# A change to a kernel

A Trainium2 kernel in raw Bass. Each change is traced through the code before it is run; then its result is given, and at the end why.

## The inputs

From the reference program:

~~~python
D_MODEL = 1024
BATCH = 1
SEQ = 256
DEPTH = 1
RET_HEADS = 4
RET_QK_DIM = 128
RET_V_DIM = 256
RET_CHUNK = 128
RET_QK_W = RET_HEADS * RET_QK_DIM
RET_V_W = RET_HEADS * RET_V_DIM
NA_HEADS = 8
NA_HEAD_DIM = 64
NA_W = NA_HEADS * NA_HEAD_DIM
GRID_W = 64
NA_WIN_ROWS = 8
NA_WIN_COLS = 16
NA_Q_BLOCK_COLS = 16
NA_K_BLOCK_COLS = 32
NA_REL_ROWS = 2 * NA_WIN_ROWS - 1
NA_REL_COLS = 2 * NA_WIN_COLS - 1
D_FF = 2816
RMS_EPS = 1e-6
ROPE_BASE = 10000.0
NEG_INF = -1e30
MIX_SPLITS = (RET_QK_W, RET_QK_W, RET_V_W, RET_V_W, NA_W, NA_W, NA_W, D_MODEL, D_MODEL)
MIX_IN_W = sum(MIX_SPLITS)
DEPTH_2 = 2
N_MIXERS = 2
N_MOBA_LAYERS = (DEPTH_2 + 1) // 2
N_DIFF_LAYERS = DEPTH_2 // 2
MOBA_HEAD_DIM = 64
MOBA_HEADS = D_MODEL // MOBA_HEAD_DIM
MOBA_BLOCK = 256
MOBA_TOPK = 3
MOBA_Q_CHUNK = 16
DIFF_HEAD_DIM = 64
DIFF_HEADS = D_MODEL // (2 * DIFF_HEAD_DIM)
DIFF_Q_BLOCK = 128
D_FF_2 = 4 * D_MODEL
ROPE_THETA = 500000.0
MOBA_ROT = MOBA_HEAD_DIM // 4
LN_EPS = 1e-5
def setup_inputs(seed=0):
    out = dict(first_inputs(seed))
    for name, value in second_inputs(seed + 1).items():
        if name != "x":
            out[name + "_2"] = value
    return out
def setup_inputs(seed=0):
    import zlib
    import numpy as np
    out = dict(_drawn_inputs(seed))
    spreads = {}
    factors = {'na_rel_bias': 8.0,
     'ffn2_post_norm': 3.357,
     'diff_lam_q1_2': 5.783,
     'diff_lam_k1_2': 4.168,
     'diff_lam_k2_2': 3.695,
     'diff_subln_g_2': 8.0}
    for name, (base, spread) in spreads.items():
        noise = np.random.default_rng([zlib.crc32(name.encode()), seed]).standard_normal(out[name].shape)
        drawn = base * np.exp(spread * noise) if base else spread * noise
        out[name] = __import__('jax').numpy.asarray(drawn.astype(out[name].dtype))
    for name, factor in factors.items():
        out[name] = (out[name] * factor).astype(out[name].dtype)
    return out
~~~

## The kernel

This version passes the check below. Parts that the changes do not touch are left out, as marked.

~~~python
from contextlib import ExitStack
import math
import numpy as np
import concourse.bass as bass
from concourse import mybir
ALU = mybir.AluOpType
ACT = mybir.ActivationFunctionType
AX = mybir.AxisListType
F32 = mybir.dt.float32
F32R = mybir.dt.float32r
U32 = mybir.dt.uint32
I32 = mybir.dt.int32
P = 128
# ... lines 14 to 17 left out
BANK = 512
# ... lines 19 to 27 left out
UNIT = 2048
RING = 6
AHEAD = 4
# ... lines 31 to 69 left out
BY_UNIT = (S_MIX, S_MOBA, S_DIFF)
ROOTED = (S_MOBA, S_MLP1, S_DIFF, S_MLP2)
PARTS_BEFORE = {S_FFN1: 0, S_MIX: 3, S_FFN2: 5, S_MOBA: 8, S_MLP1: 10, S_DIFF: 13, S_MLP2: 15}
OUT_BANK = {S_FFN1: 0, S_MIX: 4, S_FFN2: 0, S_MOBA: 4, S_MLP1: 0, S_DIFF: 4, S_MLP2: 0}
def quarter_bank(b, t, h):
# ... lines 75 to 80 stand in the diff
    return quarter(b, t, h) if b else 2 * h + t + 1
def by_pairs(b, t, h):
    return h == 0 and (1 <= b and t == 0 or b > S_MOBA)
def pair_no(b, t):
    return b if b <= S_MOBA else 2 * b + t - S_MOBA - 1
def quarter_buffer(b, t, h):
    return h if b else t
C_F1, C_MIX, C_F2, C_C, C_LNG, C_LNB = 0, 8, 16, 24, 32, 64
# ... lines 89 to 105 left out
def ring_slot(u):
    return u % RING
def landed(u):
    return 32 * (u // RING + 1)
class Steps:
    def __init__(self, sem):
        self.sem, self.n = sem, 0
    def inc(self, ins):
        ins.then_inc(self.sem, 1)
        self.n += 1
    def wait(self, eng):
        eng.wait_ge(self.sem, self.n)
def two_blocks_kernel(nc, d, out):
    with ExitStack() as ctx:
        def sb(name, shape, dt=F32):
            return ctx.enter_context(nc.sbuf_tensor(name, shape, dt))
        def sem(name):
            return ctx.enter_context(nc.semaphore(name))
# ... lines 124 to 126 left out
        w_raw = sb("w_raw", [P, RING, UNIT])
        lo_w = at("lo_w", [P, RING, UNIT], w_base)
        hi_w = sb("hi_w", [P, RING, UNIT], F32R)
        x = sb("x", [P, NT, D])
        xT_both = sb("xT", [P, KD, 2, SEQ], F32R)
        xT_hi, xT_lo = xT_both[:, :, 0, :], xT_both[:, :, 1, :]
# ... lines 133 to 147 left out
        vec_cols = sb("vec_cols", [P, 96])
# ... lines 149 to 175 left out
        ps = ctx.enter_context(nc.psum_tensor("ps", [P, 8 * BANK], F32))
        def bank(b, n=1):
            return ps[:, b * BANK:(b + n) * BANK]
        def part(off, n, t=None):
# ... lines 180 to 224 left out
        ada_mlp = part(4096, 2 * UNIT)
# ... lines 226 to 228 left out
        w_landed = [sem(f"w_landed{i}") for i in range(RING)]
        w_hi, w_lo, w_used = sem("w_hi"), sem("w_lo"), sem("w_used")
# ... lines 231 to 238 left out
        xT_done, xT_out, xT_lo_done = sem("xT_done"), sem("xT_out"), sem("xT_lo_done")
# ... lines 240 to 248 left out
        mod_landed = [sem("mod_landed0"), sem("mod_landed1")]
        mod_step = sem("mod_step")
        piece_done, mod_sums = sem("piece_done"), sem("mod_sums")
        vec_step, pool_step = sem("vec_step"), sem("pool_step")
# ... lines 253 to 259 stand in the diff
        exponent_done, decay_done = sem("exponent_done"), sem("decay_done")
        ret_s, ret_p, ret_y, ret_sq, ret_out = (sem("ret_" + n) for n in ("scores", "probs", "sums", "squares", "out"))
        gate_rg, gated, half_merged, merged = sem("gate_rg"), sem("gated"), sem("half_merged"), sem("merged")
        rel_zero, rel_in, rel_out, bias_in, bias_done = (
            sem(n) for n in ("rel_zero", "rel_in", "rel_out", "bias_in", "bias_done"))
# ... lines 265 to 281 left out
        def out_part(s, t, n):
            return bank(OUT_BANK[s] + 2 * t + n)
        def tile(t):
            return slice(t * P, (t + 1) * P)
        def half_cols(h):
            return slice(h * BANK, (h + 1) * BANK)
        @block.sync
        def _(sp):
# ... lines 290 to 292 left out
            def unit(u, src, k):
                slot_free(u)
                dst = w_raw[:, ring_slot(u), :].rearrange("p (k n) -> p k n", k=k)
                sp.dma_start(dst, src).then_inc(w_landed[ring_slot(u)], 32)
            def swiglu_in(u, w, i, half):
                slot_free(u)
                dst = w_raw[:, ring_slot(u), :].rearrange("p (k g f) -> p k g f", k=4, g=2)
                for g in range(2):
                    src = w[:, 4 * half:4 * half + 4, g, i * FF_B:(i + 1) * FF_B]
                    sp.dma_start(dst[:, :, g, :], src).then_inc(w_landed[ring_slot(u)], 16)
            def swiglu(u0, w_in, w_out):
                w_in = w_in.rearrange("(k p) (g f) -> p k g f", p=P, g=2)
                w_out = w_out.rearrange("(b k p) n -> p b k n", p=P, k=2)
                def out_unit(u, i):
                    slot_free(u)
                    dst = w_raw[:, ring_slot(u), :].rearrange("p (k n) -> p k n", k=2)
                    src = w_out[:, i:i + 1, :, :].rearrange("p b k n -> p (b k) n")
                    sp.dma_start(dst, src).then_inc(w_landed[ring_slot(u)], 32)
# ... lines 311 to 359 left out
            def first_half(w, half):
                dst = w_raw[:, 0, :].rearrange("p (k g f) -> p k g f", k=4, g=2)
                w = w.rearrange("(k p) (g f) -> p k g f", p=P, g=2)
                for g in range(2):
                    sp.dma_start(dst[:, 2 * half:2 * half + 2, g, :], w[:, 2 * half:2 * half + 2, g, 0:FF_B])\
                        .then_inc(w_landed[0] if half else first_landed, 16)
# ... lines 366 to 400 left out
        def _(pe):
            def low_ready(u):
                pe.wait_ge(w_lo, u + 1)
# ... lines 404 to 407 left out
            def in_unit(u, lhs, c0, banks, first, last, ch=None, part=False, tiles=range(NT)):
                low_ready(u)
                rhi = hi_w[:, ring_slot(u), :].rearrange("p (k n) -> p k n", k=4)
                rlo = lo_w[:, ring_slot(u), :].rearrange("p (k n) -> p k n", k=4)
                for t in tiles:
                    for k in range(4):
                        c = c0 + k
                        if t == 0 and ch is not None:
                            pe.wait_ge(ch_lo, ch + c + 1)
                        mm = three(bank(banks[t]), lhs[0][:, c, tile(t)], lhs[1][:, c, tile(t)], rhi[:, k, :],
                                   rlo[:, k, :], first and k == 0, last and k == 3)
# ... lines 419 to 422 left out
            def down_part(u, h, c0, t, n, first, last):
                rhi = hi_w[:, ring_slot(u), :].rearrange("p (k n) -> p k n", k=2)
                rlo = lo_w[:, ring_slot(u), :].rearrange("p (k n) -> p k n", k=2)
                for k in range(2):
                    mm = three(bank(2 * t + n), h[0][:, h[2] + c0 + k, tile(t)], h[1][:, h[2] + c0 + k, tile(t)],
                               rhi[:, k, half_cols(n)], rlo[:, k, half_cols(n)], first and k == 0, last and k == 1)
                return mm
            def down_unit(u, h, c0, first):
                low_ready(u)
                for t in range(NT):
                    for n in range(2):
                        mm = down_part(u, h, c0, t, n, first, False)
                mm.then_inc(w_used, 1)
            def down_tail(s, units, last_T, src, lo_done=hidT_lo):
                (u, h, c0, b), rest = units[0], units[1:]
                low_ready(u)
                pe.wait_ge(lo_done, b + 1)
                for n in range(2):
                    down_part(u, h, c0, 0, n, False, False)
# ... lines 442 to 446 left out
                for (u, h, c0, b), n in order:
                    low_ready(u)
                    pe.wait_ge(lo_done, b + 1)
                    mm = down_part(u, h, c0, 0, n, False, u == units[-1][0])
                    if u == units[-1][0]:
                        mm.then_inc(part_done, 1)
                for u, h, c0, b in units:
                    mm = down_part(u, h, c0, 1, 0, False, u == units[-1][0])
                mm.then_inc(part_done, 1)
                for i, (u, h, c0, b) in enumerate(units):
                    down_part(u, h, c0, 1, 1, False, u == units[-1][0]).then_inc(w_used, 1)
# ... lines 458 to 461 left out
            def x_quarter_T(b, t, h, src):
                if b == 0:
                    pe.wait_ge(ld_x[t], 16)
                elif b - 1 in RMS_STAGES:
                    pe.wait_ge(x_quarter, quarter(b - 1, t, h))
# ... lines 467 to 478 stand in the diff
                    pe.wait_ge(xT_lo_pair, pair_no(b, t))
                elif u == 0 and t == 0:
                    pe.wait_ge(first_x, 1)
                else:
                    pe.wait_ge(xT_lo_done, entry_quarter(b, t, half))
# ... lines 484 to 491 stand in the diff
                    if by_pairs(b, t, half) and k == 2:
                        pe.wait_ge(xT_lo_done, entry_quarter(b, t, half))
                    mm = three(bank(4 + 2 * block + t), xT_hi[:, 4 * half + k, tile(t)], xT_lo[:, 4 * half + k, tile(t)],
                               rhi[:, k, :], rlo[:, k, :], half == 0 and k == 0, half == 1 and k == 3)
# ... lines 496 to 523 left out
            def quadrant_sums(first, n, b):
                pe.wait_ge(piece_done, first + n)
                pe.matmul(ps[:, b * BANK:b * BANK + 16 * n], quad[:, :], piece_sums[:, 16 * first:16 * (first + n)],
# ... lines 527 to 532 left out
            xT = (xT_hi, xT_lo)
# ... lines 534 to 562 left out
            def mlp(s, u0, b0, t0):
                def up_turned(j):
# ... lines 565 to 569 left out
                    low_ready(u)
                    whi = hi_w[:, ring_slot(u), :].rearrange("p (k f) -> p k f", k=KD)
                    wlo = lo_w[:, ring_slot(u), :].rearrange("p (k f) -> p k f", k=KD)
                    for f in range(2):
                        dst, cols = bank(pair + f), slice(f * P, (f + 1) * P)
                        for k in range(KD):
                            both = xT_both[:, k, :, :].rearrange("p s n -> p (s n)")
                            if k > 0:
                                pe.matmul(dst[:, 0:SEQ], wlo[:, k, cols], xT_hi[:, k, :], start=False, stop=False)
                            mm = pe.matmul(dst, whi[:, k, cols], both, start=k == 0, stop=k == KD - 1)
                            if k == 0:
                                pe.matmul(dst[:, 0:SEQ], wlo[:, k, cols], xT_hi[:, k, :], start=False, stop=False)
# ... lines 582 to 609 left out
            def idle_products(n):
                for _ in range(n):
                    pe.matmul(ps[:, 3 * BANK:3 * BANK + SEQ], piece_acc[:, 0, 0:P], piece_acc[:, 0, SEQ:2 * SEQ],
                              start=True, stop=True)
            pe.wait_ge(still_zero, 1)
            idle_products(6)
            pe.wait_ge(ld_ident, 16)
            pe.wait_ge(ld_vec, VEC_LOADS)
            pe.transpose(ps[:, 2 * BANK:2 * BANK + 32], vec_rows[0:32, :], ident[0:32, 0:32]).then_inc(vecT, 1)
            x_quarter_T(0, 0, 0, x)
# ... lines 620 to 625 stand in the diff
            swiglu(S_FFN1, U_FFN1, B_FFN1, None)
            entry(U_MIX, S_MIX, x)
            def ret_scores(h):
                pe.wait_ge(headT_out, 3)
                if h >= 2:
# ... lines 631 to 649 left out
            def na_scores_of(pair):
# ... lines 651 to 654 left out
                for e in range(2):
                    row = slice(NA_D * e, NA_D * e + NA_D)
# ... lines 657 to 736 left out
            def attention(s, u0, pb, hb, ab, ch_o, diff):
# ... lines 738 to 744 left out
                def scores(c):
# ... lines 746 to 748 left out
                    for e in range(2):
                        row = slice(HD * e, HD * e + HD)
# ... lines 751 to 864 left out
        def _(act):
            def split_hi(u):
                if u >= N_UNITS:
                    return
                act.wait_ge(w_landed[ring_slot(u)], landed(u))
                act.activation(hi_w[:, ring_slot(u), :], w_raw[:, ring_slot(u), :], ACT.Copy).then_inc(w_hi, 1)
            def chunk_his(first, n, off, dst, dst0, scale=None):
                for k in range(n):
                    act.wait_ge(chunksT, first + (k | 1) + 1 - (CH_RET + KD if first >= CH_DIFF_O else CH_RET))
                    src = ps[:, off(k):off(k) + SEQ]
                    act.activation(dst[:, dst0 + k, :], src, ACT.Copy,
                                   scale=1.0 if scale is None else scale[:, k:k + 1]).then_inc(ch_act, 1)
            def quarter_out(b, t, h, scale, offset=None):
                n = entry_quarter(b, t, h)
                act.wait_ge(xT_done, n)
                if n > 2:
                    act.wait_ge(xT_lo_done, n - 2)
# ... lines 882 to 891 left out
                ins.then_inc(xT_out, 1)
# ... lines 893 to 895 left out
            def normalise(s, t):
                act.wait_ge(shift_done, 2 * (s - S_MOBA) + t + 1)
                for h in range(2):
                    z = zt[:, t, half_cols(h)]
                    act.activation(z, z, ACT.Identity, scale=rstd[:, t:t + 1], bias=shift[:, t:t + 1])\
# ... lines 901 to 908 left out
            def after_rms(s, next_unit, scale, offset=None):
# ... lines 910 to 912 left out
                split_hi(next_unit + 2)
                out_squares(s, 1, 0)
                quarter_out(b, 0, 0, scale, offset)
                quarter_out(b, 0, 1, scale, offset)
# ... lines 917 to 919 left out
                quarter_out(b, 1, 0, scale, offset)
                quarter_out(b, 1, 1, scale, offset)
                if offset is None:
                    x_squares(s, 1)
                split_hi(next_unit + 3)
            def after_ln(s, next_unit):
                b = s + 1
                scale, offset = aff_a[:, b - S_MOBA, :], aff_b[:, b - S_MOBA, :]
                root_of(s, 0)
                normalise(s, 0)
                quarter_out(b, 0, 0, scale, offset)
                quarter_out(b, 0, 1, scale, offset)
                root_of(s, 1)
                normalise(s, 1)
                quarter_out(b, 1, 0, scale, offset)
                quarter_out(b, 1, 1, scale, offset)
                split_hi(next_unit + 3)
            def small_vectors():
                act.wait_ge(small_in, 2)
                act.activation(dk[:, 1, :], dk[:, 0, :], ACT.Exp, scale=-1.0).then_inc(small_exp, 1)
                act.activation(lam[:, 2:4], lam[:, 0:2], ACT.Exp).then_inc(small_exp, 1)
            def swiglu(u0, b0, n, between=None):
                def activation(b, i):
                    act.wait_ge(w_used, u0 + 2 if i == 0 else u0 + 3 * i + 1 + (i == N_FF - 1) * -1)
                    if i >= 1:
                        act.wait_ge(hid_done, b)
                    for t in range(NT):
                        pair = 4 + 2 * (i % 2)
                        ins = act.activation(act_s[:, t, 0:FF_B], ps[:, (pair + t) * BANK:(pair + t) * BANK + FF_B],
                                             ACT.Silu, scale=rstd_x[:, t:t + 1])
                    ins.then_inc(act_done, 1)
                def hidden_hi(b, i):
                    act.wait_ge(hidT, b + 1)
                    off = (4 + 2 * (i % 2)) * BANK
                    hi, _, c0 = ffn_hT[i % 3]
                    act.activation(hi[:, c0:c0 + 2, :], ps[:, off:off + 2 * SEQ].rearrange("p (c n) -> p c n", c=2),
                                   ACT.Copy).then_inc(hidT_hi, 1)
                if u0 == U_FFN1:
                    act.wait_ge(rstd_x_done, n)
                    activation(b0, 0)
                    split_hi(u0 + LEAD + 1)
                else:
                    split_hi(u0 + LEAD + 1)
# ... lines 963 to 965 left out
                for i in range(N_FF - 2):
                    u, b = u0 + 2 + 3 * i, b0 + i
                    split_hi(u + LEAD)
                    hidden_hi(b, i)
                    split_hi(u + LEAD + 1)
                    activation(b + 1, i + 1)
                    split_hi(u + LEAD + 2)
# ... lines 973 to 975 left out
                split_hi(next_unit - 1)
# ... lines 977 to 979 left out
                split_hi(next_unit)
                split_hi(next_unit + 1)
            def mlp(u0, b0, t0):
                def activation(b, i):
                    act.wait_ge(w_used, u0 + 2 if i == 0 else u0 + 4 * i)
                    if i >= 1:
                        act.wait_ge(hid_done, b)
                    pair = 4 + 2 * (i % 2)
                    act.activation(act_s, bank(pair, 2).rearrange("p (t n) -> p t n", t=NT), ACT.Relu)\
                       .then_inc(act_done, 1)
                def hidden_hi(b, i):
                    act.wait_ge(hidT, b + 1)
                    pair = 4 + 2 * (i % 2)
                    hi, _, c0 = mlp_hT[i % 2]
                    act.activation(hi[:, c0:c0 + 4, :], bank(pair, 2).rearrange("p (c n) -> p c n", c=4),
                                   ACT.Copy).then_inc(hidT_hi, 1)
                def low_part(j):
# ... lines 997 to 999 left out
                    pair = bank(4 + 2 * (j % 2), 2).rearrange("p (f s n) -> p f s n", f=2, s=2)
                    act.activation(turned_lo, pair[:, :, 1, :], ACT.Copy).then_inc(up_low, 1)
                def turned_hi(j):
                    act.wait_ge(up_sq, t0 + j + 1)
                    hi, _, c0 = turned_hT[j % 4]
                    act.activation(hi[:, c0:c0 + 2, :], turned_sq, ACT.Copy).then_inc(turned_hi_done, 1)
                split_hi(u0 + 4)
                activation(b0, 0)
                split_hi(u0 + 5)
                hidden_hi(b0, 0)
                split_hi(u0 + 6)
                activation(b0 + 1, 1)
                for u in range(7, 10):
                    split_hi(u0 + u)
                hidden_hi(b0 + 1, 1)
                for j in range(N_TURN - 1):
                    low_part(j)
                    split_hi(u0 + 10 + 2 * j)
                    turned_hi(j)
                    if j < N_TURN - 2:
                        split_hi(u0 + 11 + 2 * j)
                low_part(N_TURN - 1)
                split_hi(u0 + 31)
                turned_hi(N_TURN - 1)
                split_hi(u0 + 32)
                if u0 == U_MLP1:
                    split_hi(u0 + 33)
                    split_hi(u0 + 34)
            def vector(dst, src):
                act.dma_start(dst, src).then_inc(ld_vec, 16)
            for col, name in ((C_F1, "ffn1_pre_norm"), (C_MIX, "mix_pre_norm"), (C_F2, "ffn2_pre_norm"), (C_C, "c_2")):
                vector(vec_rows[col:col + KD, :], d[name].rearrange("o (k p) -> (o k) p", p=P))
# ... lines 1032 to 1050 stand in the diff
            def mix_out(b):
                name, j = MIX_BLOCKS[b]
                act.wait_ge(w_used, U_MIX + 2 * b + 2)
                if b == 0:
                    act.wait_ge(rstd_x_done, 2)
# ... lines 1056 to 1063 left out
                func = {"rg": ACT.Silu, "gr": ACT.Sigmoid, "gn": ACT.Sigmoid}.get(name, ACT.Copy)
                col = slice(j * BANK, (j + 1) * BANK)
                for t in range(NT):
# ... lines 1067 to 1069 left out
                    ins = act.activation(dst, bank(4 + 2 * (b % 2) + t), func, scale=rstd_x[:, t:t + 1])
                ins.then_inc(proj_out, 1)
            u = U_MIX
            for slot in range(2 * N_MIX):
                if slot % 2 == 0 and slot >= 2:
                    mix_out(slot // 2 - 1)
                if 0 <= slot - 17 < NA_H:
# ... lines 1077 to 1080 left out
                    act.activation(na_probsT[h % 2], bank(2), ACT.Copy).then_inc(at_p, 1)
# ... lines 1082 to 1096 left out
                if 0 <= slot - 15 < NA_H:
# ... lines 1098 to 1101 left out
                    for t in range(NT):
                        ins = act.activation(na_probs[h % 2][:, t * SEQ:(t + 1) * SEQ], na_scores[:, t * SEQ:(t + 1) * SEQ],
                                             ACT.Exp, scale=-1.0, bias=top[:, 0, 0, t:t + 1],
                                             accum_out=total[:, h % 2, t:t + 1])
                    ins.then_inc(at_e, 1)
                if 0 <= slot - 19 < NA_H and slot % 2 == 1:
                    pair = (slot - 19) // 2
                    act.wait_ge(at_o, 2 * pair + 2)
                    act.activation(hT_hi[:, pair, :], ps[:, 3 * BANK:3 * BANK + SEQ], ACT.Copy).then_inc(ch_act, 1)
                split_hi(u + slot + AHEAD)
            mix_out(N_MIX - 1)
            chunk_his(CH_RET, KD, lambda k: k * SEQ, xT_hi, 0)
            for slot in range(2 * N_MIX, 2 * N_MIX + 5):
                split_hi(u + slot + AHEAD)
            chunk_his(CH_MERGED, 4, lambda k: 6 * BANK + k * SEQ, hT_hi, 0)
            for slot in range(2 * N_MIX + 5, 2 * N_MIX + 7):
                split_hi(u + slot + AHEAD)
            chunk_his(CH_MERGED + 4, 4, lambda k: k * SEQ, xT_hi, 4)
            split_hi(U_FFN2 + 1)
            after_rms(S_MIX, U_FFN2, vec_cols[:, C_F2:C_F2 + KD])
            swiglu(U_FFN2, B_FFN2, 3)
            after_rms(S_FFN2, U_MOBA, aff_a[:, 0, :], aff_b[:, 0, :])
            def attention(u0, pb, hb, ab, ch_o, diff):
                def project_out(b):
# ... lines 1126 to 1130 left out
                    for t in range(NT):
                        dst = v2[:, t, j * BANK:(j + 1) * BANK] if name == "v" else stage2[n % 2][:, t, :]
                        ins = act.activation(dst, bank(4 + 2 * (b % 2) + t), ACT.Copy)
                    ins.then_inc(proj_out, 1)
                def weights_out(c):
# ... lines 1136 to 1139 left out
                    act.activation(dst[:, 0:n], ps[:, 2 * BANK:2 * BANK + n], ACT.Copy).then_inc(at_p, 1)
                def exps(c):
# ... lines 1142 to 1146 left out
                    for e in range(2):
                        for t, cols in enumerate([slice(0, P), slice(P, 3 * P)]):
                            pr = probs[c % 2][:, e * 3 * P:(e + 1) * 3 * P][:, cols]
                            ins = act.activation(pr, pr, ACT.Exp, scale=-1.0, bias=top[:, c % 2, e, t:t + 1],
# ... lines 1151 to 1161 left out
                def modulation_rows(n):
                    act.wait_ge(mod_T, n + 1)
                    rows, off = (32, 3 * BANK + SEQ) if n else (64, 3 * BANK)
                    act.activation(mod_rows[0:rows, :], ps[0:rows, off:off + P], ACT.Copy).then_inc(mod_row, 1)
                def norm_root_of(n):
                    act.wait_ge(norm_in, n + 1)
                    act.activation(head_root[:, n, :], head_sq[:, 2 * n:2 * n + 2, :].rearrange("p c t -> p (c t)"),
                                   ACT.Sqrt, scale=1.0 / P).then_inc(norm_root, 1)
                def pair_his(n):
                    base = PAIR_BANK[n] * BANK
                    chunk_his(ch_o + 2 * n, 2, lambda k: base + k * SEQ, xT_hi, 2 * n)
                def output_hi(c):
                    act.wait_ge(at_o, ab + c + 1)
                    act.activation((hT_hi if c < 4 else xT_hi)[:, c, :], ps[:, 3 * BANK + SEQ:4 * BANK], ACT.Copy)\
                       .then_inc(ch_act, 1)
                def last_heads_out():
                    act.wait_ge(headT, hb + 4)
                    act.wait_ge(headT_out, hb + 3)
                    act.activation(k2T[1], bank(0, 2).rearrange("p (c n) -> p c n", c=4), ACT.Copy).then_inc(headT_out, 1)
# ... lines 1181 to 1256 left out
            act.activation(z, z, ACT.Identity, scale=rstd[:, 0:1], bias=shift[:, 0:1]).then_inc(side_normed, 1)
            root_of(S_MLP2, 1)
        @block.vector
        def _(vec):
            steps = Steps(vec_step)
            def then(ins):
                steps.inc(ins)
                steps.wait(vec)
            def split_lo(u):
                if u >= N_UNITS:
                    return
                vec.wait_ge(w_hi, u + 1)
                vec.tensor_tensor(lo_w[:, ring_slot(u), :], w_raw[:, ring_slot(u), :], hi_w[:, ring_slot(u), :].bitcast(F32),
                                  ALU.subtract).then_inc(w_lo, 1)
            def split_lo_half(u, h):
                cols = slice(h * UNIT // 2, (h + 1) * UNIT // 2)
                vec.wait_ge(w_hi, u + 1)
                ins = vec.tensor_tensor(lo_w[:, ring_slot(u), cols], w_raw[:, ring_slot(u), cols],
# ... lines 1275 to 1277 left out
                else:
                    steps.wait(vec)
                    ins.then_inc(w_lo, 1)
            def chunk_los(first, n, off, hi, lo, dst0, scale=None):
                for k in range(n):
                    vec.wait_ge(ch_act, first + (k | 1) + 1)
                    src = ps[:, off(k):off(k) + SEQ]
                    h = hi[:, dst0 + k, :].bitcast(F32)
                    if scale is None:
                        ins = vec.tensor_tensor(lo[:, dst0 + k, :], src, h, ALU.subtract)
                    else:
                        ins = vec.scalar_tensor_tensor(out=lo[:, dst0 + k, :], in0=src, scalar=scale[:, k:k + 1],
                                                       in1=h, op0=ALU.mult, op1=ALU.subtract)
                    ins.then_inc(ch_lo, 1)
            def quarter_split(b, t, h):
                src = quarter_f32[quarter_buffer(b, t, h)].rearrange("p (c n) -> p c n", c=4)
                hi, lo = xT_hi[:, 4 * h:4 * h + 4, tile(t)], xT_lo[:, 4 * h:4 * h + 4, tile(t)]
                if by_pairs(b, t, h):
# ... lines 1296 to 1299 left out
                    hi, lo, src = hi[:, 2:4, :], lo[:, 2:4, :], src[:, 2:4, :]
                vec.wait_ge(xT_out, entry_quarter(b, t, h))
                then(vec.tensor_copy(hi, src))
                vec.tensor_tensor(lo, src, hi.bitcast(F32), ALU.subtract).then_inc(xT_lo_done, 1)
# ... lines 1304 to 1327 left out
            def x_factor(n):
                vec.wait_ge(xsq_done, NT * n)
                rsqrt(rstd_x[:, :], sq_x[:, :], NT, 1.0 / D, RMS_EPS)
                vec.engine_nop().then_inc(rstd_x_done, 1)
# ... lines 1332 to 1337 left out
            def rms_finish(s, t):
                first, v = newton[:, 0, 3:4], newton[:, 1, 3:4]
# ... lines 1340 to 1369 left out
            def ln_moments(t, h):
                z = zt[:, t, half_cols(h)]
                steps.wait(vec)
# ... lines 1373 to 1375 left out
            def ln_variance(s, t):
                steps.wait(vec)
# ... lines 1378 to 1389 left out
            def ln_finish(t):
                v = newton[:, 0, 3:4]
                steps.wait(vec)
# ... lines 1393 to 1422 left out
            def finish():
# ... lines 1424 to 1427 left out
                def shifted(t, h):
                    steps.wait(vec)
# ... lines 1430 to 1442 left out
            def hidden_lo(b, i, chunks, h):
                hi, lo, c0 = h
                vec.wait_ge(hidT_hi, b + 1)
                src = ps[:, (4 + 2 * (i % 2)) * BANK:(4 + 2 * (i % 2)) * BANK + chunks * SEQ]
                vec.tensor_tensor(lo[:, c0:c0 + chunks, :], src.rearrange("p (c n) -> p c n", c=chunks),
                                  hi[:, c0:c0 + chunks, :].bitcast(F32), ALU.subtract).then_inc(hidT_lo, 1)
            def piece_half(p, half, buf):
                vec.wait_ge(mod_landed[half], 16 * p + 16)
                acc = piece_acc[:, 0, :]
                for k in range(4):
# ... lines 1453 to 1458 left out
                    else:
                        vec.wait_ge(mod_step, KD * p + c)
                        ins = vec.scalar_tensor_tensor(out=acc, in0=row, scalar=c_act[:, c:c + 1], in1=acc,
# ... lines 1462 to 1468 left out
            def mod_columns(n, b, c0, cols):
                vec.wait_ge(mod_sums, n)
                for g in range(4):
                    rows = slice(32 * g, 32 * g + 32)
                    src = ps[rows, b * BANK:b * BANK + 4 * cols].rearrange("p (c g) -> p c g", g=4)[:, :, g]
                    ins = vec.tensor_tensor(mod_cols[rows, c0:c0 + cols], src, adab_cols[rows, c0:c0 + cols], ALU.add)
                then(ins)
            def swiglu(u0, b0, first, p0, n_pieces, between=None, sums=None):
                def product(b, i):
# ... lines 1478 to 1480 left out
                    for t in range(NT):
                        off = (4 + 2 * (i % 2) + t) * BANK + FF_B
                        ins = vec.scalar_tensor_tensor(out=hid[:, t, 0:FF_B], in0=ps[:, off:off + FF_B],
# ... lines 1484 to 1492 left out
                for i in range(N_FF - 2):
                    u, b = u0 + 2 + 3 * i, b0 + i
                    piece = p0 + i - first if 0 <= i - first < n_pieces else None
# ... lines 1496 to 1523 left out
            def mlp(u0, b0, t0, s_before, p0=None):
# ... lines 1525 to 1529 left out
                def turned_square(j):
                    pair = bank(4 + 2 * (j % 2), 2).rearrange("p (f s n) -> p f s n", f=2, s=2)
# ... lines 1532 to 1536 left out
                def turned_low(j):
                    hi, lo, c0 = turned_hT[j % 4]
                    vec.wait_ge(turned_hi_done, t0 + j + 1)
                    vec.tensor_tensor(lo[:, c0:c0 + 2, :], turned_sq, hi[:, c0:c0 + 2, :].bitcast(F32), ALU.subtract)\
# ... lines 1541 to 1588 left out
            def mod_affine(j):
                layer, g = (0, 3) if j == 1 else (1, 3 * (j - 2))
                mods = mod_cols[:, :].rearrange("p (l g k) -> p l g k", l=2, g=6)
                ln_g = vec_cols[:, C_LNG:C_LNG + 4 * KD].rearrange("p (j k) -> p j k", k=KD)
                ln_b = vec_cols[:, C_LNB:C_LNB + 4 * KD].rearrange("p (j k) -> p j k", k=KD)
# ... lines 1594 to 1596 left out
            def later_vectors():
                vec.wait_ge(vecT, 2)
                vec.tensor_copy(vec_cols[:, C_LNG:C_LNG + 64], ps[:, 2 * BANK:2 * BANK + 64])
                vec.tensor_copy(adab_cols[:, :], ps[:, 2 * BANK + P:2 * BANK + P + 96]).then_inc(vec_out, 1)
            def small_vectors():
# ... lines 1602 to 1622 left out
                then(vec.tensor_tensor(lam[:, 0:1], lam[:, 3:4], lam[:, 2:3], ALU.subtract))
                then(vec.tensor_scalar(lam[:, 0:1], lam[:, 0:1], -LAMBDA_INIT, None, ALU.add))
                then(vec.tensor_scalar(subln[:, :], subln[:, :], 1.0 - LAMBDA_INIT, None, ALU.mult))
            vec.memset(piece_acc[:, 0, :], 0.0).then_inc(still_zero, 1)
            vec.memset(table_in[:, :], 0.0).then_inc(table_zero, 1)
# ... lines 1628 to 1663 stand in the diff
            vec.wait_ge(ld_tab, 16 * 3)
            for slot in range(2 * N_MIX):
                if 0 <= slot - 15 < NA_H:
                    h = slot - 15
                    vec.wait_ge(at_s, h + 1)
# ... lines 1669 to 1673 left out
                    then(vec.scalar_tensor_tensor(out=na_scores, in0=bank(h % 2), scalar=-NA_D ** -0.5,
                                                  in1=bias[h % 2].rearrange("p t n -> p (t n)"),
                                                  op0=ALU.mult, op1=ALU.subtract))
# ... lines 1677 to 1688 left out
                if slot in (2, 4):
# ... lines 1690 to 1693 left out
                    for t in range(NT):
# ... lines 1695 to 1702 left out
                        vec.tensor_tensor(a, tm[0], tm[1], ALU.subtract)
                        ins = vec.tensor_tensor(b, tm[2], tm[3], ALU.add)
# ... lines 1705 to 1707 left out
                if slot in (4, 6, 8, 10):
                    n = slot // 2 - 2
                    vec.wait_ge(headT, n + 1)
                    vec.tensor_copy([qT, kT, nqT, nkT][n], bank(2 * (n % 2), 2).rearrange("p (c n) -> p c n", c=4))\
                       .then_inc(headT_out, 1)
                if 0 <= slot - 9 < RET_H:
# ... lines 1714 to 1718 left out
                    vec.scalar_tensor_tensor(out=ret_probs[h % 2], in0=bank(h % 2), scalar=RET_DK ** -0.5,
# ... lines 1720 to 1736 left out
                if slot in (16, 18):
# ... lines 1738 to 1740 left out
                    col = slice(j * BANK, (j + 1) * BANK)
                    vec.tensor_tensor(y_nat[:, :, col], y_nat[:, :, col], silu_rg[j], ALU.mult).then_inc(gated, 1)
                if 0 <= slot - 19 < NA_H and slot % 2 == 1:
                    pair = (slot - 19) // 2
                    vec.wait_ge(ch_act, CH_NA + pair + 1)
                    vec.tensor_tensor(hT_lo[:, pair, :], ps[:, 3 * BANK:3 * BANK + SEQ], hT_hi[:, pair, :].bitcast(F32),
                                      ALU.subtract).then_inc(ch_lo, 1)
                split_lo(U_MIX + slot + AHEAD)
            def both(first):
                return bank(first, 2).rearrange("p (t n) -> p t n", t=NT)
            u = U_MIX + 2 * N_MIX
            cols = [slice(0, BANK), slice(BANK, 2 * BANK)]
            chunk_los(CH_RET, KD, lambda k: k * SEQ, xT_hi, xT_lo, 0)
            split_lo(u + AHEAD)
            for n in range(2):
                vec.wait_ge(w_used, u + n + 1)
                vec.wait_ge(proj_out, PB_MIX + N_MIX)
                vec.tensor_tensor(g_na[:, :, cols[n]], g_na[:, :, cols[n]], both(6 - 2 * n), ALU.mult)\
                   .then_inc(half_merged, 1)
                split_lo(u + n + 1 + AHEAD)
            split_lo(u + 3 + AHEAD)
            def merge(n):
                vec.wait_ge(w_used, u + 4 + 2 * n)
                vec.wait_ge(half_merged, n + 1)
                then(vec.tensor_tensor(g_ret[:, :, cols[n]], g_ret[:, :, cols[n]], both(2 * n), ALU.mult))
                vec.tensor_tensor(g_ret[:, :, cols[n]], g_ret[:, :, cols[n]], g_na[:, :, cols[n]], ALU.add)\
                   .then_inc(merged, 1)
            merge(0)
            split_lo(u + 4 + AHEAD)
            chunk_los(CH_MERGED, 4, lambda k: 6 * BANK + k * SEQ, hT_hi, hT_lo, 0)
            split_lo(u + 5 + AHEAD)
            merge(1)
            split_lo(u + 6 + AHEAD)
            chunk_los(CH_MERGED + 4, 4, lambda k: k * SEQ, xT_hi, xT_lo, 4)
            split_lo(u + 7 + AHEAD)
# ... lines 1776 to 1778 left out
            def attention(u0, pb, hb, ab, ch_o, diff):
                def rotate(n):
# ... lines 1781 to 1793 left out
                    vec.tensor_tensor(a, tm[0], tm[1], ALU.subtract)
                    vec.tensor_tensor(b, tm[2], tm[3], ALU.add).then_inc(rot_done, 1)
                def heads_out(n):
                    vec.wait_ge(headT, hb + n + 1)
                    dst = [q2T[0], k2T[0], q2T[1], k2T[1]][n]
                    vec.tensor_copy(dst, bank(0, 2).rearrange("p (c n) -> p c n", c=4)).then_inc(headT_out, 1)
# ... lines 1800 to 1814 left out
                def combine(c):
                    vec.wait_ge(at_e, ab + c + 1)
                    vec.wait_ge(at_t, ab + c)
                    first, second = total[:, c % 4, 0:NT], total[:, c % 4, NT:2 * NT]
# ... lines 1819 to 1823 left out
                    for t, cols in enumerate([slice(0, P), slice(P, 3 * P)]):
                        ins = vec.scalar_tensor_tensor(out=probs_w[:, cols], in0=probs[c % 2][:, 3 * P:6 * P][:, cols],
# ... lines 1826 to 1828 left out
                def shares(c):
# ... lines 1830 to 1834 left out
                    for t, cols in enumerate([slice(0, P), slice(P, 3 * P)]):
                        n = (t + 1) * P
                        ins = vec.tensor_tensor(both[:, :, cols], both[:, :, cols],
# ... lines 1838 to 1869 left out
                def outputs(c):
# ... lines 1871 to 1877 left out
                    else:
                        vec.wait_ge(ch_act, ch_o + c + 1)
                        hi, lo = (hT_hi, hT_lo) if c < 4 else (xT_hi, xT_lo)
# ... lines 1881 to 1974 left out
        def _(pool):
# ... lines 1976 to 1992 left out
            pool.wait_ge(w_lo, AHEAD)
# ... lines 1994 to 2003 left out
            pool.wait_ge(w_lo, RING + 1)
# ... lines 2005 to 2038 left out
            pool.wait_ge(xT_lo_done, quarter(S_FFN2, 1, 1))
# ... lines 2040 to 2102 left out
~~~

## The check

Each version is built for the chip and then run in the instruction-level simulator with its race detector on. The run must end, and the outputs must be finite and agree with the reference within bounds. A version can fail by a data race, a semaphore race, a deadlock, NaN or inf, wrong values, a read of memory that it has not written, or a refusal by the build. The simulator fills memory that was never written with NaN and refuses most reads of bytes that still belong to an earlier tile. The race detector takes semaphore waits and drains, with what follows from them, as order. Queue order serves between TensorE's matmuls and transposes, except in the row-tile case below; on another engine it does not order a compute instruction's write after an earlier compute instruction's read, whatever the distance. It also counts as data races, when nothing orders them, two engines on one PSUM bank and 32-partition quadrant, reads included; two matmuls from different row tiles of one tiling mode into one bank and quadrant; and two Pool instructions in which different Q7 cores both read or both write the same 16 partitions, the cores being counted from each operand's start partition. A wait on an engine's compute instruction covers its earlier compute instructions. Most reads of SBUF or PSUM bytes last written under another tensor's name are refused, padding included.

## Change 1, to the kernel above

~~~diff
--- before.py
+++ after.py
@@ -75,6 +75,8 @@
     if b >= 1 and b - 1 in BY_UNIT:
         return 2 * t + h
     return (6, 7, 0, 1)[2 * t + h]
+def first_chunk(c):
+    return (quarter_bank(0, 0, 0), 5)[c // 2] * BANK + c % 2 * P
 def quarter(b, t, h):
     return 4 * b + 2 * t + h + 1
 def entry_quarter(b, t, h):
@@ -253,7 +255,7 @@
         ld_ident, ld_x = sem("ld_ident"), [sem("ld_x0"), sem("ld_x1")]
         table_zero, still_zero = sem("table_zero"), sem("still_zero")
         first_landed, first_hi, first_lo = sem("first_landed"), sem("first_hi"), sem("first_lo")
-        first_x = sem("first_x")
+        first_x, first_x_hi = sem("first_x"), sem("first_x_hi")
         ld_vec, ld_vec2, ld_const, ld_row, ld_tab = sem("ld_vec"), sem("ld_vec2"), sem("ld_const"), sem("ld_row"), sem("ld_tab")
         vecT, vec_out, c_done = sem("vecT"), sem("vec_out"), sem("c_done")
         small_exp, small_in = sem("small_exp"), sem("small_in")
@@ -467,12 +469,12 @@
                 else:
                     pe.wait_ge(z_quarter, quarter(b - 1 - S_MOBA, t, h))
                 for c in range(4):
-                    off = quarter_bank(b, t, h) * BANK + c * P
+                    off = first_chunk(c) if (b, t, h) == (0, 0, 0) else quarter_bank(b, t, h) * BANK + c * P
                     mm = pe.transpose(ps[:, off:off + P], src[:, t, (4 * h + c) * P:(4 * h + c + 1) * P], ident[:, :])
                 mm.then_inc(xT_done, 1)
             def entry_unit(u, b, t, block, half, between=None):
-                if u == 0:
-                    pe.wait_ge(first_lo, 1)
+                if u <= 1:
+                    pe.wait_ge(first_lo, u + 1)
                 else:
                     low_ready(u)
                 if by_pairs(b, t, half):
@@ -484,8 +486,8 @@
                 rhi = hi_w[:, ring_slot(u), :].rearrange("p (k n) -> p k n", k=4)
                 rlo = lo_w[:, ring_slot(u), :].rearrange("p (k n) -> p k n", k=4)
                 for k in range(4):
-                    if u == 0 and k == 2:
-                        pe.wait_ge(w_lo, 1)
+                    if u <= 1 and k == 2:
+                        low_ready(u)
                         pe.wait_ge(xT_lo_done, entry_quarter(b, t, half))
                     if k == 2 and between is not None:
                         between()
@@ -620,6 +622,7 @@
             x_quarter_T(0, 1, 0, x)
             x_quarter_T(0, 0, 1, x)
             x_quarter_T(0, 1, 1, x)
+            idle_products(4)
             for u, block, half in [(U_FFN1, 0, 0), (U_FFN1 + 1, 0, 1), (U_FFN1 + 2, 1, 0)]:
                 for t in range(NT):
                     entry_unit(u, 0, t, block, half)
@@ -1032,19 +1035,26 @@
             act.wait_ge(table_zero, 2)
             act.activation(table_in[:, 1:2], table_in[:, 0:1], ACT.Copy)
             f1 = vec_cols[:, C_F1:C_F1 + KD]
+            act.wait_ge(vec_out, 1)
+            act.wait_ge(xT_done, 1)
+            for c in (2, 3):
+                src = ps[:, first_chunk(c):first_chunk(c) + P]
+                act.activation(xT_hi[:, c, tile(0)], src, ACT.Copy, scale=f1[:, c:c + 1]).then_inc(first_x_hi, 1)
             act.wait_ge(first_landed, 32)
             act.activation(hi_w[:, 0, 0:UNIT // 2], w_raw[:, 0, 0:UNIT // 2], ACT.Copy).then_inc(first_hi, 1)
             act.wait_ge(w_landed[0], 32)
             act.activation(hi_w[:, 0, UNIT // 2:UNIT], w_raw[:, 0, UNIT // 2:UNIT], ACT.Copy).then_inc(w_hi, 1)
-            act.wait_ge(vec_out, 1)
             quarter_out(0, 1, 0, f1)
             quarter_out(0, 0, 1, f1)
-            split_hi(1)
+            act.wait_ge(w_landed[ring_slot(1)], landed(1))
+            act.activation(hi_w[:, 1, 0:UNIT // 2], w_raw[:, 1, 0:UNIT // 2], ACT.Copy).then_inc(first_hi, 1)
+            act.activation(hi_w[:, 1, UNIT // 2:UNIT], w_raw[:, 1, UNIT // 2:UNIT], ACT.Copy).then_inc(w_hi, 1)
             quarter_out(0, 1, 1, f1)
-            for u in range(2, AHEAD):
-                split_hi(u)
+            split_hi(2)
             for t in range(NT):
                 x_squares(-1, t)
+            for u in range(3, AHEAD):
+                split_hi(u)
             act.activation(c_act[:, :], vec_cols[:, C_C:C_C + KD], ACT.Silu).then_inc(c_done, 1)
             swiglu(U_FFN1, B_FFN1, 1, small_vectors)
             after_rms(S_FFN1, U_MIX, vec_cols[:, C_MIX:C_MIX + KD])
@@ -1628,36 +1638,39 @@
             vec.memset(ln_eps[:, :], LN_EPS).then_inc(table_zero, 1)
             vec.wait_ge(vecT, 1)
             vec.tensor_copy(vec_cols[:, 0:32], ps[:, 2 * BANK:2 * BANK + 32]).then_inc(vec_out, 1)
-            def first_quarter(c0):
-                vec.wait_ge(xT_done, 1)
-                if c0 == 0:
-                    vec.wait_ge(vec_out, 1)
-                hi, lo = xT_hi[:, :, tile(0)], xT_lo[:, :, tile(0)]
-                src = bank(quarter_bank(0, 0, 0)).rearrange("p (c n) -> p c n", c=4)
-                for c in (c0, c0 + 1):
-                    steps.inc(vec.tensor_scalar(hi[:, c, :], src[:, c, :], vec_cols[:, C_F1 + c:C_F1 + c + 1], None, ALU.mult))
-                steps.wait(vec)
-                for c in (c0, c0 + 1):
-                    ins = vec.scalar_tensor_tensor(out=lo[:, c, :], in0=src[:, c, :], scalar=vec_cols[:, C_F1 + c:C_F1 + c + 1],
-                                                   in1=hi[:, c, :].bitcast(F32), op0=ALU.mult, op1=ALU.subtract)
-                    if c == 2:
-                        ins.then_inc(xT_out, 1)
-                ins.then_inc(xT_lo_done if c0 else first_x, 1)
-            first_quarter(0)
+            hi, lo = xT_hi[:, :, tile(0)], xT_lo[:, :, tile(0)]
+            first = [ps[:, first_chunk(c):first_chunk(c) + P] for c in range(4)]
+            def first_low_part(c):
+                return vec.scalar_tensor_tensor(out=lo[:, c, :], in0=first[c], scalar=vec_cols[:, C_F1 + c:C_F1 + c + 1],
+                                                in1=hi[:, c, :].bitcast(F32), op0=ALU.mult, op1=ALU.subtract)
+            def low_half(u, h):
+                cols = slice(h * UNIT // 2, (h + 1) * UNIT // 2)
+                return vec.tensor_tensor(lo_w[:, u, cols], w_raw[:, u, cols], hi_w[:, u, cols].bitcast(F32), ALU.subtract)
+            vec.wait_ge(xT_done, 1)
+            vec.wait_ge(vec_out, 1)
+            for c in range(2):
+                steps.inc(vec.tensor_scalar(hi[:, c, :], first[c], vec_cols[:, C_F1 + c:C_F1 + c + 1], None, ALU.mult))
+            steps.wait(vec)
+            first_low_part(0)
+            first_low_part(1).then_inc(first_x, 1)
+            vec.wait_ge(first_x_hi, 2)
+            first_low_part(2).then_inc(xT_out, 1)
+            first_low_part(3).then_inc(xT_lo_done, 1)
             vec.wait_ge(first_hi, 1)
-            vec.tensor_tensor(lo_w[:, 0, 0:UNIT // 2], w_raw[:, 0, 0:UNIT // 2], hi_w[:, 0, 0:UNIT // 2].bitcast(F32),
-                              ALU.subtract).then_inc(first_lo, 1)
-            first_quarter(2)
+            low_half(0, 0).then_inc(first_lo, 1)
             vec.wait_ge(w_hi, 1)
-            vec.tensor_tensor(lo_w[:, 0, UNIT // 2:UNIT], w_raw[:, 0, UNIT // 2:UNIT],
-                              hi_w[:, 0, UNIT // 2:UNIT].bitcast(F32), ALU.subtract).then_inc(w_lo, 1)
+            low_half(0, 1).then_inc(w_lo, 1)
             quarter_split(0, 1, 0)
             quarter_split(0, 0, 1)
-            split_lo(1)
+            vec.wait_ge(first_hi, 2)
+            low_half(1, 0).then_inc(first_lo, 1)
+            vec.wait_ge(w_hi, 2)
+            low_half(1, 1).then_inc(w_lo, 1)
             quarter_split(0, 1, 1)
-            for u in range(2, AHEAD):
+            split_lo(2)
+            x_factor(1)
+            for u in range(3, AHEAD):
                 split_lo(u)
-            x_factor(1)
             vec.wait_ge(c_done, 1)
             swiglu(U_FFN1, B_FFN1, 1, 0, PIECES[0], small_vectors)
             after_rms(S_FFN1, U_MIX, row_ffn, 0.5)
~~~

### Trace

1. The hunks in order:
   - `first_chunk(c)` gives PSUM offsets for the first quarter.
   - `first_x_hi` is a new semaphore.
   - The (0,0,0) transposes use those offsets. `entry_unit` treats units 0 and 1 alike, with `first_lo` at `u + 1` and `low_ready(u)` at k=2.
   - `idle_products(4)` is added after the x transposes and writes bank 3.
   - On ScalarE, `vec_out` is waited on earlier and chunks 2 and 3 of `xT_hi` are written there. Unit 1 is split by halves, and `x_squares` moves ahead of `split_hi(3)`.
   - On VectorE, the first quarter is rewritten, unit 1's low part is halved, and `x_factor(1)` moves ahead of `split_lo(3)`.

2. Offsets. `(6, 7, 0, 1)[2 * t + h]` gives bank 6 for (0,0,0). Chunks 0 and 1 therefore go to bank 6 at columns 0 and 128, and chunks 2 and 3 to bank 5 at columns 0 and 128. The later quarters (1,0), (0,1), (1,1) take banks 0, 7, 1. `vecT` uses bank 2 and the idle products bank 3. None overlaps. One `xT_done` increment sits on the last transpose, and PE completes in program order, so a value of 1 covers all four chunks.

3. Does PE overwrite bank 5 while chunks 2 and 3 are being read? `bank(4 + 2 * block + t)` reaches bank 5 for unit 0, t=1.
   - The t=0 trip writes bank 4 only.
   - Before any t=1 matmul, PE waits `xT_lo_done >= entry_quarter(0,1,0)`, which is 2*0+1+1 = 2.
   - Increment 1 is on `first_low_part(3)`, VectorE's last read of bank 5. Increment 2 is in `quarter_split(0, 1, 0)`.
   - ScalarE's reads of bank 5 precede `first_x_hi` = 2, which VectorE waited for before `first_low_part(2)`.
   
   Both readers are ordered before the write. Unit 2 writes banks 6 and 7 after unit 1 has waited for counts 3 and 4, so those readers are also finished.

4. Do two engines share a bank during the first quarter? VectorE reads bank 6 for chunks 0 and 1 while ScalarE reads bank 5. VectorE enters bank 5 only after `vec.wait_ge(first_x_hi, 2)`. PE is meanwhile in banks 0, 7, 1 and 3. ScalarE's next PSUM reads are `quarter_out` of banks 0, 7 and 1. No pair meets in one bank and quadrant.

5. Who writes `xT_hi` and `xT_lo`, tile 0, before PE reads?
   - Chunks 0 and 1: hi by VectorE, then `steps.wait(vec)`, then lo, with `first_x` on chunk 1's. PE waits for `first_x` at u=0, t=0.
   - Chunks 2 and 3: hi by ScalarE, lo by VectorE after `first_x_hi` = 2. PE reaches k=2 only after `xT_lo_done >= 1`, which carries the ScalarE writes through VectorE's wait.
   
   `steps.n` rises by 2 rather than 4 in total, and the count is kept in Python, so later waits follow it. The scale operand f1 is read by ScalarE after `vec_out >= 1`. The values remain hi = round(src·f1) and lo = src·f1 − hi.

6. Can `xT_out`, raised by both engines, satisfy a wait wrongly? VectorE raises it once on `first_low_part(2)` and ScalarE raises it in each `quarter_out`. `quarter_split(0,1,0)` waits for 2. A second ScalarE increment comes from `quarter_out(0,0,1)`, whose n=3 makes it wait `xT_lo_done >= 1`, after VectorE's increment. Value 2 thus needs VectorE's one and quarter (1,0)'s one. Then 3 is (0,1) and 4 is (1,1), the latter also waiting `xT_lo_done >= 2` before reusing buffer 1. The printed waits name values 2, 3 and 4 only, so each is met by one set of increments.

7. Unit 1 in halves. `w_landed[1]` reaches 32, which is `landed(1)`. ScalarE writes hi columns 0..1023 (`first_hi` = 2), then 1024..2047 (`w_hi` = 2). VectorE waits `first_hi` 2 for low half 0 and `w_hi` 2 for low half 1. `lo_w` is placed at `w_base`, so it may overlie `w_raw`. Does low half 0 destroy bytes that a later read names `w_raw`? ScalarE's second activation and `low_half(1, 1)` both read only columns 1024 up, outside the 1024 columns written. The first-half read precedes `first_hi` = 2. Nothing is read under the wrong name.

8. PE's view of unit 1: `first_lo >= 2` covers k=0,1 (2×512 = 1024 columns), and `w_lo >= 2` at k=2 covers the rest. Both t trips repeat these waits harmlessly. The counts then continue: unit 2 gives `w_hi` 3 and `w_lo` 3, unit 3 gives 4 and 4, as `split_lo` and Pool's `w_lo` 4 expect. The two `first_lo` increments come from one engine in order, so the wait for 1 is met by the first.

9. Deadlock among the earlier waits. `vec_out` needs `vecT`, whose PE transpose needs the vector loads. The loads shown are issued before this region of the ScalarE queue, and the hunk puts no load after the new wait. `xT_done` needs the x load and `ident`, neither shown to rest on a later ScalarE step. `first_x_hi` needs only those. After that, ScalarE runs unit 2, squares, unit 3, and VectorE runs unit 2, `x_factor`, unit 3. `xsq_done` = 2 precedes `w_hi` = 4, which matches. The bodies of `x_squares` and `rsqrt` are left out. The printed callers show no wait from either toward unit 3, and no cycle appears.

10. Could moving `x_squares` expose its hidden scratch? It formerly followed `split_hi(2)` and `split_hi(3)`, whose waits are on weight DMAs. Only unit 3's landing is lost in front of it. That orders no VectorE reader, and the x tiles were already loaded when `xT_done` reached 4. `x_factor` writes `rstd_x` before its first ScalarE consumer, which still waits `rstd_x_done`.

11. `idle_products(4)` reads `piece_acc[:, 0, :]`, zeroed before `still_zero`. Could VectorE's `piece_half` overwrite it during these reads? With first=1 the piece starts at loop trip 1. SwiGLU activation waits `w_used >= u0 + 2`, signalled by PE after the idle products, and product and `hidden_lo` depend on that through ScalarE. The exact piece line is left out, but the visible chain reaches it. Bank 3's first useful group comes later on PE, and no reader is active there.

12. Names and space: nested functions assign their own `hi`, `lo` and `first`, and the new closures are called immediately. One semaphore is added, and no SBUF. ScalarE may read PSUM and write SBUF. The riskiest new access is the bank 5 pair of chunks against unit 0's t=1 product, closed by `xT_lo_done >= 2` together with `first_x_hi`. No fault is found, and the forecast is a pass, with residual doubt in the omitted bodies.

Verdict before the run: it passes the check (chance of passing: 88 in 100).

### Result

The version passed the check. It also gave the right result on a Trainium2 chip.

## Why change 1 passed

A near version failed with a semaphore race:

~~~text
SemaphoreRace: DVE (I-8276) waits for semaphore $125 xT_out >= 1, which can be met by DVE (I-8274) (incremented it to 1) and also by Activation (I-6934) (incremented it to 2): on hardware the wait may pass after either.
~~~

From that version to this one:

~~~diff
--- before.py
+++ after.py
@@ -1652,10 +1652,8 @@
                 steps.inc(vec.tensor_scalar(hi[:, c, :], first[c], vec_cols[:, C_F1 + c:C_F1 + c + 1], None, ALU.mult))
             steps.wait(vec)
-            steps.inc(first_low_part(0))
-            steps.wait(vec)
+            first_low_part(0)
             first_low_part(1).then_inc(first_x, 1)
             vec.wait_ge(first_x_hi, 2)
             first_low_part(2).then_inc(xT_out, 1)
-            vec.wait_ge(xT_out, 1)
             first_low_part(3).then_inc(xT_lo_done, 1)
             vec.wait_ge(first_hi, 1)
~~~

The easiest place to break is `xT_out`, which two engines raise. VectorE raises it once, on `first_low_part(2)`; ScalarE raises it in each `quarter_out`. For `quarter_out(0, 1, 0, f1)`, `entry_quarter` gives 2*0 + 1 + 1 = 2, so `if n > 2` is false and nothing printed orders its increment against VectorE's.

The near version had `vec.wait_ge(xT_out, 1)` between `first_low_part(2)` and `first_low_part(3)`. It also had a `steps` wait after `first_low_part(0)`, on another semaphore than the one the message names. The message names that situation: a VectorE wait for 1, which VectorE's increment to 1 meets and an Activation increment to 2 can also meet. That the Activation increment is the one in `quarter_out(0, 1, 0, f1)` is likely; the message gives only its id.

This version has no wait for 1. Its first printed wait is 2, in `quarter_split(0, 1, 0)`. ScalarE's next increment comes from `quarter_out(0, 0, 1, f1)`, where n = 3 brings `act.wait_ge(xT_lo_done, n - 2)`, met by `first_low_part(3)` after VectorE's increment. So 2 needs exactly one increment from each engine.

The rule behind the message: an increment that a wait did not count, but that could meet it in place of a counted one, must be ordered after that wait or after the increments that it counted. Bank 5 is kept right by `first_x_hi` and by PE's wait for `xT_lo_done` at 2 before t=1.

The trace in hindsight. The forecast was right, and step 6 decided it: it showed that value 2 needs VectorE's increment and quarter (1,0)'s, through `xT_lo_done >= 1`. Steps 3 to 5 rightly close bank 5 and the chunks. One sentence of step 6 is too wide: the printed waits on `xT_out` name 2, 3 and 4 only for b = 0, since `quarter_split` waits for `entry_quarter(b, t, h)`, which is 5 or more for later b. The verdict does not rest on it, because after the first quarter only ScalarE's `quarter_out` is shown raising `xT_out`. Steps 9, 10 and 11 rested partly on left-out lines, among them the bodies of `x_squares` and `rsqrt` and the line that starts a piece; step 7 only supposed where `lo_w` lies. The simulator pass settles those doubts for its checks, and the separate chip run gave the right result.

To carry over. When a change makes two engines raise one semaphore, check for every awaited value that each increment which the wait does not count is ordered after the wait or after the increments that it counts; the lowest value is at risk where the other engine's first increment is ordered after neither.
